# A change to a kernel

A Trainium2 kernel in Tile. Each change is traced through the code before it is run; then its result is given, and at the end why.

## The inputs

From the reference program:

~~~python
D_MODEL = 1024
BATCH = 1
SEQ = 512
DEPTH = 1
GRID_W = 64
D_MIX = D_MODEL
EPS = 1e-6
CONV_W = 256
CONV_K = 3
NA_HEADS = 4
NA_DH = 64
NA_W = NA_HEADS * NA_DH
NA_KH = 8
NA_KW = 16
GDN_HEADS = 4
GDN_DK = 128
GDN_DV = 128
GDN_W = GDN_HEADS * GDN_DV
GDN_CONV_K = 3
GDN_CHUNK = 64
GDN_QKV = 2 * GDN_HEADS * GDN_DK + GDN_W
IN_SPLITS = (CONV_W, CONV_W, CONV_W, NA_W, NA_W, NA_W, GDN_QKV, GDN_W, 2 * GDN_HEADS, 2 * GDN_HEADS)
D_IN = 3 * CONV_W + 3 * NA_W + GDN_QKV + GDN_W + 4 * GDN_HEADS
N_GROUPS = 4
EXPERTS_PER_GROUP = 8
N_EXPERTS = N_GROUPS * EXPERTS_PER_GROUP
TOP_K = 2
D_EXPERT = 512
MOE_BLOCK = 256
CHUNK = 64
HEAD_DIM = 64
N_HEADS_FOX = 8
N_HEADS_CHUNK = 8
WIDTH_FOX = N_HEADS_FOX * HEAD_DIM
WIDTH_CHUNK = N_HEADS_CHUNK * HEAD_DIM
LEFT_CHUNKS = 8
BAND_CHUNKS = LEFT_CHUNKS + 1
REL_CLIP = 128
Q_BLOCK = 128
D_FF = 2816
CONV_WIDTH = 3
LN_EPS = 1e-5
N_MOD = 6
PROJ_COLS = sum(PROJ_SIZES)
_drawn_inputs = setup_inputs
def setup_inputs(seed=0):
    out = dict(first_inputs(seed))
    for name, value in second_inputs(seed + 1).items():
        if name != "x":
            out[name + "_2"] = value
    return out
def setup_inputs(seed=0):
    import zlib
    import numpy as np
    out = dict(_drawn_inputs(seed))
    spreads = {}
    factors = {'norm_mix_w': 4.857,
     'norm_ffn_w': 15.078,
     'na_rpb': 50.373,
     'gdn_a_log': 2.99,
     'gdn_norm_w': 41.841,
     'router_group_b': 64.0,
     'router_expert_b': 64.0,
     'rel_bias_2': 5.837,
     'conv_b_2': 8.0,
     'b_ada_2': 6.537,
     'ln1_b_2': 5.416,
     'ln2_b_2': 5.681}
    for name, (base, spread) in spreads.items():
        noise = np.random.default_rng([zlib.crc32(name.encode()), seed]).standard_normal(out[name].shape)
        drawn = base * np.exp(spread * noise) if base else spread * noise
        out[name] = __import__('jax').numpy.asarray(drawn.astype(out[name].dtype))
    for name, factor in factors.items():
        out[name] = (out[name] * factor).astype(out[name].dtype)
    return out
~~~

## The kernel

This version passes the check below. Parts that the changes do not touch are left out, as marked.

~~~python
import math
from contextlib import ExitStack, contextmanager
import concourse.bass as bass
import concourse.tile as tile
from concourse import bass_utils, mybir
from concourse._compat import with_exitstack
F32 = mybir.dt.float32
F32R = mybir.dt.float32r
BF16 = mybir.dt.bfloat16
I32 = mybir.dt.int32
AF = mybir.ActivationFunctionType
OP = mybir.AluOpType
AX = mybir.AxisListType
P = 128
T = 512
D = 1024
KT = D // P
NTT = T // P
NEG = -1.0e30
CAP = 64
NE = 32
NS, NS2, NS3 = 3, 5, 2
XLAG = 2
NPRE = 4
NOV = 2
# ... lines 26 to 42 stand in the diff
WB = 4
LEAD = 12.0
LA = 4
AE = (0, 0, 1, 1)
QB, PTB, NCB = 12, 4, 4
NR = T // CAP - 1
# ... lines 49 to 58 left out
def order_tiles(spec):
    c, out = {}, []
    for ch in spec:
        i = c[ch] = c.get(ch, -1) + 1
        out.append(("g", "kqv".index(ch), i) if ch in "kqv" else ("c", i // 3, i % 3) if ch == "c" else (ch, i, 0))
    return out
TILES = order_tiles(ORD)
_COLS = {}
# ... lines 67 to 73 stand in the diff
_ROWS = {}
_n = 0
for _name, _w in (("dtb", 8), ("alog", 8), ("rbias", 36), ("bf", 8), ("iota", 32), ("e512", 32)):
    _ROWS[_name] = (_n, _n + _w)
    _n += _w
NROW = _n
_CM = {n: i for i, n in enumerate(("LT", "GT", "LE", "GE", "L16", "L32", "L64"))}
NCM = len(_CM)
class Plan:
    def __init__(self):
        self.st, self.now, self.at = [], 0.0, {}
    def add(self, prio, gen, after=0.0):
        self.st.append([prio, len(self.st), self.now + after, gen, ()])
        self.st.sort(key=lambda s: s[:2])
    def done(self, name, after=0.0):
        self.at[name] = self.now + after
    def run(self):
        while self.st:
            best, soon = None, 1e9
            for s in self.st:
                if any(n not in self.at for n in s[4]):
                    continue
                r = max([s[2]] + [self.at[n] for n in s[4]])
                if r <= self.now:
                    best = s
                    break
                soon = min(soon, r)
            if best is None:
                assert soon < 1e9, [(s[0], s[4]) for s in self.st]
                self.now = soon
                continue
            c = next(best[3], None)
            if c is None:
                self.st.remove(best)
            elif isinstance(c[0], str):
                best[4], best[2] = c, self.now
            else:
                self.now += c[0]
                best[2], best[4] = self.now + c[1], ()
def run_all(*gens):
    for g in gens:
        for _ in g:
            pass
@with_exitstack
def kernel_body(ctx: ExitStack, tc: tile.TileContext, a: dict, out, dbg=None, stop=99):
    nc = tc.nc
    PSUM = bass.MemoryType.PSUM
    def open_pool(name, stack=None, **kw):
        s = ExitStack() if stack is None else stack
        return s, s.enter_context(tc.tile_pool(name=name, bufs=1, reuse_waits="tile", **kw))
    const = ctx.enter_context(tc.tile_pool(name="const", bufs=1))
    stream = ctx.enter_context(tc.tile_pool(name="stream", bufs=NS))
    ps = ctx.enter_context(tc.tile_pool(name="ps", bufs=8, space=PSUM))
    small = ctx.enter_context(tc.tile_pool(name="small", bufs=3))
    dpool = ctx.enter_context(tc.tile_pool(name="rows_dram", bufs=1, space=bass.MemoryType.DRAM))
    uid = [0]
    def nm(s):
        uid[0] += 1
        return f"{s}_{uid[0]}"
    def bank():
        return ps.tile([P, 512], F32, tag="b", name=nm("b"))
    def wtile(src, pool=None, tag="ws"):
        kw = {"xs": {"bufs": 2}, "kg": {"bufs": 1}, "we": {"bufs": NE4}}.get(tag, {})
        t = (pool or stream).tile([P, 2048], F32, tag=tag, name=nm(tag), **kw)
        n = 1
        for x in src.shape[1:]:
            n *= x
        v = t[:, :n]
        if len(src.shape) == 4:
            v = v.rearrange("p (a b c) -> p a b c", a=src.shape[1], b=src.shape[2])
        elif len(src.shape) == 3:
            v = v.rearrange("p (a b) -> p a b", a=src.shape[1])
        nc.sync.dma_start(v, src)
        return v
    def mm(o, l, r, start, stop):
        nc.tensor.matmul(o, l, r, start=start, stop=stop)
    def stt(o, i0, s, i1, op0, op1, **kw):
        return nc.vector.scalar_tensor_tensor(o, i0, s, i1, op0=op0, op1=op1, **kw)
    def tt(o, i0, i1, op, eng=None):
        (eng or nc.vector).tensor_tensor(o, i0, i1, op)
    def ts_(o, i0, s1, s2, op0, op1=None, eng=None):
        if op1 is None:
            (eng or nc.vector).tensor_scalar(o, i0, s1, None, op0=op0)
        else:
            (eng or nc.vector).tensor_scalar(o, i0, s1, s2, op0=op0, op1=op1)
    def f32v(x):
        return x.bitcast(F32)
    ENG = (mybir.EngineType.PE, mybir.EngineType.DVE, mybir.EngineType.Activation)
# ... lines 162 to 165 left out
    def in_order(chain=True, ENG=ENG):
        traced = nc.cur_bb.bb.instructions
        last = traced[-1]
        yield
        n = next(k for k in reversed(range(len(traced))) if traced[k] is last) + 1
        prev = {}
        for i in reversed(traced[:n]):
            if i.engine in ENG and i.engine not in prev:
                prev[i.engine] = i
                if len(prev) == len(ENG):
                    break
        for i in traced[n:]:
            if i.engine in ENG:
                if i.engine in prev:
                    order(i, prev[i.engine])
                if chain:
                    prev[i.engine] = i
# ... lines 183 to 188 left out
    ident = const.tile([P, P], F32, name="ident")
    ones = const.tile([P, P], F32, name="ones")
# ... lines 191 to 195 left out
    def col(n, i=None, w=1):
        s, e = _COLS[n]
        return cols[:, s:e] if i is None else cols[:, s + i:s + i + w]
# ... lines 199 to 206 left out
    def row_dram(colv, n, pool, scale=1.0):
        tp = bank()
        nc.tensor.transpose(tp[0:n, 0:colv.shape[0]], colv, ident)
        t = pool.tile([n, P], F32, name=nm("rt"))
# ... lines 211 to 247 left out
    def square(pool, t):
        s_ = pool.tile([P, T], F32, tag="sq", name=nm("sq"), bufs=3)
# ... lines 250 to 260 left out
        for _ in range(3):
# ... lines 262 to 264 left out
    def split(hi, lo, src, leng=None):
        nc.scalar.copy(hi, src)
        tt(lo, src, f32v(hi), OP.subtract, leng)
    class Act:
        def __init__(self, pool, n, tag, bufs):
            self.hi, self.lo = [], []
            for _ in range(n):
                self.hi.append(pool.tile([P, T], F32R, tag=tag, name=nm(tag), bufs=bufs))
                self.lo.append(pool.tile([P, T], F32R, tag=tag, name=nm(tag), bufs=bufs))
    def wsplit(pool, src, shape, bufs, leng=None):
# ... lines 275 to 302 left out
        nc.scalar.activation(t1, t1, AF.Exp, scale=-1.0)
# ... lines 304 to 314 left out
    def c2(name, shape=(P, T), dt=F32):
        return CN.tile(list(shape), dt, tag="t2", name=nm(name), bufs=8)
    def c4(name, shape, dt=F32R):
        return c4p[1].tile(list(shape), dt, tag="w4", name=nm(name), bufs=2 * NW)
    def csplit(src, shape, leng=None):
# ... lines 320 to 325 left out
        nc.scalar.activation(t, x, AF.Tanh, scale=0.5)
# ... lines 327 to 336 left out
    def ada(pool, wname, mod, b, w=None):
        w = wtile(a[wname][b]) if w is None else w
        for j in range(2):
            sc = pool.tile([P, D], BF16, tag="adascr", name=nm("adascr"))
# ... lines 341 to 362 left out
        def tile(shape, dt, tag=None, name=None, bufs=None):
            return ht(tag or name, dt)
# ... lines 365 to 375 left out
    def begin_front():
# ... lines 377 to 413 left out
        rs = small.tile([P, NTT], F32, tag="rs", name=nm("rs"), bufs=2)
# ... lines 415 to 475 left out
            ada_next.append((wn_, md, b, wtile(a[wn_][b]) if wn_ != "c2" else None))
# ... lines 477 to 479 left out
        for _ in range(n):
# ... lines 481 to 496 left out
    def nat_out():
# ... lines 498 to 506 left out
        for jp in range(2):
            nv = ht("nv").rearrange("p (j f) -> p j f", j=2)
            for i in range(2):
                src = nvd[:, 16 * (2 * jp + i):16 * (2 * jp + i) + 16, :].rearrange("r c f -> c r f")
# ... lines 511 to 537 left out
        nc.scalar.activation(o, src, AF.Copy, scale=taps[1])
# ... lines 539 to 547 left out
    def post_nqk(i, o):
        t = na["qk"[i % 2]][i // 2] = c2("nqk")
        nc.scalar.activation(t.rearrange("p (c r) -> p r c", r=8), o.rearrange("p (r c) -> p r c", r=8), AF.Copy,
                             scale=(1.0 if i % 2 else 0.125))
# ... lines 552 to 558 left out
    def post_kqv2(kind, h, cv):
# ... lines 560 to 574 left out
        sc = 1.0 if kind == 0 else float(P)
# ... lines 576 to 599 left out
    def na_units():
# ... lines 601 to 603 left out
        def finish(x):
# ... lines 605 to 613 left out
            for t in range(t0, t1 + 1):
                d_, s_ = PT[t][:, (i - first[t]) * P:(i - first[t] + 1) * P], tp[:, (t - t0) * P:(t - t0 + 1) * P]
# ... lines 616 to 637 left out
        for h in range(4):
# ... lines 639 to 641 left out
            PT = [ht("PT") for _ in range(4)]
# ... lines 643 to 681 left out
    def prep(h):
        C = hs[h]
# ... lines 684 to 718 left out
        X = F1.tile([64, 16, 16], F32, tag="Xb", name=nm("Xb"), bufs=1)
# ... lines 720 to 728 left out
        XT = F1.tile([64, 16, 16], F32, tag="XbT", name=nm("XbT"), bufs=1)
# ... lines 730 to 745 left out
    def levels(h):
        C = hs[h]
        for n in ("L16", "L32", "L64"):
            bt = []
            for d in range(2):
# ... lines 751 to 753 left out
                BT = ht4("BT")
# ... lines 755 to 757 left out
            for d in range(2):
                X, XT, BT = C["X"][d], C["XT"][d], bt[d]
# ... lines 760 to 770 left out
                    nc.tensor.transpose(o[:, c * P:(c + 1) * P], C["X"][d][:, c], ident)
# ... lines 772 to 776 left out
    def scan(h):
        C = hs[h]
        Y = C["Y"]
        yield from need("v%d" % h)
        oN = ht4("oN")
        S = [None, None]
# ... lines 783 to 816 left out
                    Sn = F1.tile([P, P], F32, tag="S%d" % d, name=nm("S"), bufs=2)
# ... lines 818 to 854 left out
    def chain(*gs):
        for g_ in gs:
            yield from g_
# ... lines 858 to 918 left out
    def na_all():
        yield from need("m%d" % ORD.rindex("n"))
        yield 0.0, 2.0
        for _ in na_units():
            yield 1.5, L_NA
    with in_order(False, (mybir.EngineType.SP,)):
# ... lines 925 to 928 left out
        plan.run()
# ... lines 930 to 935 left out
    moe = ExitStack()
    stream2 = moe.enter_context(tc.tile_pool(name="stream2", bufs=NS2, reuse_waits="tile"))
    moe, M = open_pool("moe", moe)
# ... lines 939 to 942 left out
    class C2:
        @staticmethod
        def tile(shape, dt, tag=None, name=None, bufs=None):
            return c2(tag or name, shape, dt)
# ... lines 947 to 964 stand in the diff
    m0, M0 = open_pool("moe0")
    wr = M0.tile([P, KT, 64], F32, name="wr")
    nc.sync.dma_start(wr, a["w_r"])
    msk = M0.tile([P, P], F32, name="msk")
    nc.sync.dma_start(msk, a["cmat"][:, 1, :])
    codes = M0.tile([P, NR + 2, NE], F32, name="codes")
    nc.sync.dma_start(codes.rearrange("p r e -> p (r e)"), a["codes"].broadcast_to([P, (NR + 2) * NE]))
    xt = [M.tile([P, 4, T], F32, tag="xs", name=nm("xt"), bufs=2) for _ in range(2)]
# ... lines 973 to 975 left out
    xb = big.rearrange("p a b -> p (a b)").rearrange("p (j f) -> p j f", j=NTT)
    xsum = RunSum(C2, KT)
# ... lines 978 to 983 left out
    def x1_turn(m):
        tp = bank()
        for j in range(NTT):
            nc.tensor.transpose(tp[:, j * P:(j + 1) * P], xt[m][:, j * P:(j + 1) * P], ident)
        for jp in range(2):
            src = tp[:, jp * 256:jp * 256 + 256].rearrange("p (j f) -> p j f", j=2)
            d_ = xb[:, 2 * jp:2 * jp + 2, m * P:(m + 1) * P]
            if jp or m >= KT - XLAG:
# ... lines 992 to 997 stand in the diff
                w = st["wo"] if m == 0 else wtile(a["w_outT"][m // 2])
            wh, wl = wo_ahead.pop(0) if wo_ahead else csplit(w[:, m % 2], [P, KT, P])
            o = proj_T(wh, wl, yA, KT, KO)
            stt(xt[m], o, mods[:, 16 + m:17 + m], xt[m], OP.mult, OP.add)
            xsum.add(square(C2, xt[m]))
        if m == 0:
            with in_order(False):
                sel = M0.tile([P, 36], F32, name="sel")
                tt(sel, ident[:, 0:36], ident[:, 64:100], OP.add)
                stt(ab[:, 8:16], mods[:, 32:40], 1.0, col("nffn"), OP.add, OP.mult)
                pc = bank()
                for k in NT8:
                    mm(pc[:, 0:36], mods[:, 24 + k:25 + k].to_broadcast([P, P]), wr[:, k, 0:36], k == 0, k == KT - 1)
                lg0 = M0.tile([P, 36], F32, name="lg0")
                tt(lg0, pc[:, 0:36], row("rbias"), OP.add)
                tt(wr, wr, ab[:, 8:16][:, :, None].to_broadcast([P, KT, 64]), OP.mult)
                nc.sync.dma_start(G2, row_dram(mods[:, 40:48], 8, C2).broadcast_to([P, D]))
        if m >= XLAG:
# ... lines 1016 to 1021 stand in the diff
        for m in range(KT - XLAG, KT):
            x1_turn(m)
        dump("x1n", xb)
        m0.close()
        moe.close()
        ya.close()
# ... lines 1028 to 1033 stand in the diff
    for j in range(NTT):
        mm(pt[:, j * 36:(j + 1) * 36], pls[:, j * P:(j + 1) * P], sel, True, True)
    lg = M0.tile([P, NTT, 36], F32, name="lg")
    tt(lg, pt[:, :144].rearrange("p (j e) -> p j e", j=NTT), rs[:, :, None].to_broadcast([P, NTT, 36]), OP.mult)
# ... lines 1038 to 1043 stand in the diff
    def bcl(x, w):
        return x.to_broadcast([P, NTT, w])
    def first_max(vals, w, mx, oh):
        nc.vector.tensor_reduce(mx[:, :, 0], vals, axis=AX.X, op=OP.max)
        t = s3("fm", w)
        idx = s3("ix")
        io = row("iota")[:, None, :w].to_broadcast([P, NTT, w])
        tt(t, vals, bcl(mx, w), OP.is_lt)
        stt(t, t, 1000.0, io, OP.mult, OP.add)
        nc.vector.tensor_reduce(idx[:, :, 0], t, axis=AX.X, op=OP.min)
        tt(oh, io, bcl(idx, w), OP.is_equal)
# ... lines 1055 to 1059 left out
    ts_(pen, og, 1.0, -NEG, OP.subtract, OP.mult)
    tt(el.rearrange("p j (q e) -> p (j q) e", q=4), lg[:, :, 4:36].rearrange("p j (q e) -> p j q e", q=4),
       pen.rearrange("p j q -> p (j q)")[:, :, None].to_broadcast([P, NTT * 4, 8]), OP.add)
# ... lines 1063 to 1067 left out
    Ab = M0.tile([P, NTT, 32], BF16, name="Ab")
    tt(Ab, A1, A2, OP.add)
    ltb = M0.tile([P, P], BF16, name="ltb")
    nc.vector.tensor_copy(ltb, msk)
    onb = M0.tile([P, P], BF16, name="onb")
    nc.vector.tensor_copy(onb, ones)
# ... lines 1074 to 1080 left out
    key = s3("key", 32)
    tt(key, pr_[:, :128].rearrange("p (j e) -> p j e", j=NTT),
       row("e512")[:, None, :].to_broadcast([P, NTT, 32]), OP.add)
    for i, A in enumerate((A1, A2)):
        t = s3("kt", 32)
# ... lines 1086 to 1152 stand in the diff
        nc.gpsimd.indirect_dma_start(out=yd[:, :], out_offset=bass.IndirectOffsetOnAxis(ap=ri[:np_, h:h + 1], axis=0),
                                     in_=Y[:np_], in_offset=None, bounds_check=2 * T - 1, oob_is_err=False)
    seq, nis = list(WSEQ), [0]
# ... lines 1156 to 1163 stand in the diff
        if c != "x":
            seq.append(c)
        pool, tag = {"s": (stream, "ws"), "t": (stream2, "ws2"), "u": (st3[0], "ws3"), "x": (M, "xs"), "k": (M, "kg"),
                     "e": (EX, "we")}[c]
        return wtile(src, pool, tag)
    def wexp(src):
        return ahead.pop(0) if ahead else issue(src)
# ... lines 1171 to 1175 left out
    def order_w(us_):
        for i, u in enumerate(us_):
            for q in range(2):
                yield from wreq(u, q)
            if i:
                yield from wreq(us_[i - 1], 2)
        yield from wreq(us_[-1], 2)
    def static(e):
        return lambda: [[a[n][e, q] for q in range(2)] for n in ("ew1", "ew3", "ew2")]
# ... lines 1185 to 1193 stand in the diff
        nc.vector.tensor_reduce(pg[:, :, 0], eg4, axis=AX.X, op=OP.add)
        nc.vector.reciprocal(pg, pg)
        gt = M.tile([P, 2, NTT], F32, name="gt")
        ex = s3("ex")
        tt(ex, m2, m1, OP.subtract)
# ... lines 1199 to 1202 left out
        tt(gt[:, 0, :], pg[:, :, 0], dn[:, :, 0], OP.mult)
        tt(gt[:, 1, :], gt[:, 0, :], ex[:, :, 0], OP.mult)
        dump("K", K)
        dump("gt", gt)
    def expert(xs, sl, u, wexp=wexp):
        n = sl.stop - sl.start
        r = [slice(0, n), slice(P - n, P)]
        b = [bank(), bank()]
        for kh in range(2):
            w1, w3 = [wexp(x) for x in wreq(u, kh)]
            for i in range(4):
                k = 4 * kh + i
                mm(b[0][r[0], :], xs[:, k, sl], w1[:, i, :], k == 0, k == KT - 1)
                mm(b[1][r[1], :], xs[:, k, sl], w3[:, i, :], k == 0, k == KT - 1)
            if kh == 0:
                yield
        s_, g_ = c2("sil", (n, 512)), c2("ge", (n, 512))
        nc.scalar.activation(s_, b[0][r[0], :], AF.Silu)
        tt(g_, s_, b[1][r[1], :], OP.mult)
        yield
        tp = bank()
        for k in range(4):
            nc.tensor.transpose(tp[:, k * n:(k + 1) * n], g_[:, k * P:(k + 1) * P], ident[0:n, 0:n])
        gT = c2("gT", (P, 4 * n)).rearrange("p (k s) -> p k s", k=4)
        nc.scalar.copy(gT.rearrange("p k s -> p (k s)"), tp[:, :4 * n])
        yield
        b = [bank(), bank()]
        w2s = wreq(u, 2)
        for kh in range(2):
            w2 = wexp(w2s[kh])
            for i in range(2):
                k = 2 * kh + i
                for q in range(2):
                    mm(b[q][r[q], :], gT[:, k, :], w2[:, i, q * 512:(q + 1) * 512], k == 0, k == 3)
        yield [b[q][r[q], :] for q in range(2)]
# ... lines 1238 to 1248 stand in the diff
            tt(Y[r, f_], b[q], G2[r, f_], OP.mult)
    def evac_y(b, Yh, Yl, gsl, r, leng):
        for q in range(2):
            y, f_ = c2("y")[r], slice(q * 512, (q + 1) * 512)
            stt(y, b[q], gsl[r], G2[r, f_], OP.mult, OP.mult)
            split(Yh[r, f_], Yl[r, f_], y, leng)
    def scatter(Yh, Yl, S, js=range(NTT)):
        for j in js:
            for q in range(2):
                f_ = slice(q * 512, (q + 1) * 512)
                b = bank()
                mm(b, S[:, j * P:(j + 1) * P], Yh[:, f_], True, False)
                mm(b, S[:, j * P:(j + 1) * P], Yl[:, f_], False, True)
                tt(xb[:, j, f_], xb[:, j, f_], b, OP.add)
# ... lines 1263 to 1265 left out
                            max_val=NE - 1, engines=(mybir.EngineType.SP,))
        return [[a[n][bass.ds(ev, 1), q].rearrange("o p a b -> (o p) a b") for q in range(2)]
                for n in ("ew1", "ew3", "ew2")]
    late = []
    def results(u, b):
# ... lines 1271 to 1279 stand in the diff
        if "Y" not in ps_:
            ps_["Y"] = out_tile()
        evac(b, ps_["Y"], r)
        if r.stop == P:
            send(ps_["Y"], made[ps_["grp"]][2]["ri"], ps_["h"])
# ... lines 1285 to 1293 stand in the diff
            h(0)
            x = expert(u["xs"](), u["sl"], u)
            next(x)
            h(1)
            if prev:
                next(prev[1])
            h(2)
            next(x)
            h(3)
            if prev:
                results(prev[0], next(prev[1]))
                if "after" in prev[0]:
                    prev[0]["after"]()
            prev = u, x
        end(prev)
    def listing():
        with tc.issue_after(last[0].ins):
            cntf = M0.tile([P, NE], F32, name="cntf")
            nc.vector.tensor_copy(cntf, pr_[:, 128:160])
            ones_r = M0.tile([P, NR * NE], F32, name="ones_r")
            nc.vector.memset(ones_r, 1.0)
            where = M0.tile([P, NR + 2, NE], F32, name="where")
            fl = M0.tile([P, NR, NE], F32, name="fl")
            for r in range(NR):
                ts_(fl[:, r, :], cntf, float(CAP * (r + 1)), None, OP.is_gt)
            two, one, nt, no = [M0.tile([P, NE], F32, name="l%d" % i) for i in range(4)]
# ... lines 1320 to 1326 left out
            ts_(nt, nt, -2.0, float(NSG + 2 * NOV + 1), OP.mult, OP.add)
            tt(nt, nt, two, OP.mult)
            ex1 = M0.tile([P, NE], F32, name="ex1")
            ts_(ex1, no, -float(NSG + 1), 0.0, OP.add, OP.max)
# ... lines 1331 to 1333 left out
            ts_(ex1, where[:, 0, :], float(NSG), None, OP.is_gt)
            stt(where[:, 1, :], where[:, 0, :], 1.0, ex1, OP.add, OP.mult)
            tt(fl[:, 0, :], fl[:, 0, :], two, OP.subtract)
            flf = fl.rearrange("p r e -> p (r e)")
            run = M0.tile([P, NR * NE], F32, name="run")
            nc.vector.tensor_tensor_scan(run, ones_r, flf, 0.0, OP.mult, OP.add)
            stt(where[:, 2:, :].rearrange("p r e -> p (r e)"), run, float(NB), flf, OP.add, OP.mult)
            entc = M0.tile([P, 1], F32, name="entc")
            wf_ = where.rearrange("p r e -> p (r e)")
            stt(wf_, wf_, col("pos1"), codes.rearrange("p r e -> p (r e)"), OP.is_equal, OP.mult, accum_out=entc)
            nc.vector.tensor_copy(olist, bc_rows(entc, 1)[:, :P])
            oef = M0.tile([P, P], F32, name="oef")
# ... lines 1346 to 1380 stand in the diff
                evac(next(x), Y, slice(0, CAP))
                send(Y, ix["ri"], 0, CAP)
    groups = [[{"w": static(e), "n": CAP} for e in range(NPRE)]]
    for p0 in seq_g:
        g_ = []
        for p in range(p0, min(p0 + 4, NB)):
            if p < NSG:
                g_.append({"w": lambda p=p: dyn(p), "n": CAP})
# ... lines 1389 to 1411 stand in the diff
        at = 0
        pairs = [{"grp": n, "h": h} for h in range(2)]
        for i, u in enumerate(g_):
            u["xs"] = lambda n=n: made[n][0]
# ... lines 1416 to 1429 stand in the diff
            t = EX.tile([P, 2048], F32, tag="we", name=nm("yb"), bufs=NE4).rearrange("p (i f) -> p i f", i=2)
            nc.gpsimd.dma_start(t, yd.rearrange("(i j p) f -> j p i f", i=2, j=NTT)[j])
            ts.append(t)
        yield
        for j in range(NTT):
            for i in range(2):
# ... lines 1436 to 1463 stand in the diff
        nc.sync.dma_start(t, a[n].broadcast_to([P, D]))
        return t
    def mrow(pool, c, n):
        t = pool.tile([P, D], F32, name=nm(n))
        for i in range(2):
            nc.scalar.copy(t[:, i * 512:(i + 1) * 512], bc_rows(c[:, 4 * i:4 * i + 4]))
        return t
    def sc1(n, bufs=4):
        return small.tile([P, 1], F32, tag=n, name=nm(n), bufs=bufs)
# ... lines 1473 to 1475 left out
    def turned(act, us, A, B, pool, j0=0, share=9):
        n = len(us) * P
        w_ = slice(j0 * P, j0 * P + n)
        for k in NT8:
            tp = bank()[:, :n]
            for j, u in enumerate(us):
                nc.tensor.transpose(tp[:, j * P:(j + 1) * P], u[:, k * P:(k + 1) * P], ident)
            t = pool.tile([P, n], F32, tag="ntmp", name=nm("ntmp"), bufs=3)
            nc.scalar.activation(act.hi[k][:, w_], tp, AF.Identity, scale=A[:, k:k + 1], bias=B[:, k:k + 1])
            ts_(t, tp, A[:, k:k + 1], B[:, k:k + 1], OP.mult, OP.add)
            tt(act.lo[k][:, w_], t, f32v(act.hi[k][:, w_]), OP.subtract, None if k % share == share - 1 else nc.gpsimd)
# ... lines 1487 to 1489 left out
    if stop <= 4:
        run_all(scatter(*late.pop()))
        dump("x2n", xb)
# ... lines 1493 to 1520 left out
    def scaled(j):
        nmu, v, _ = sums[j]
# ... lines 1523 to 1528 left out
    NG = 8
    wcnt, w2ahead = [0], {}
    def w2_split(i):
        if i % 2 == 0:
            st["w2"] = wtile(a["w_in2T"][i // 2])
        wcnt[0] += 1
        return wsplit(B2, st["w2"][:, i % 2], (KT, P), WB, nc.gpsimd if wcnt[0] % 3 == 0 else None)
    def tile_T(i):
        wh, wl = w2ahead.pop(i, None) or w2_split(i)
        return proj_T(wh, wl, hB, KT)
    v1w = []
    v1p = [[bank() for _ in range(2)] for _ in range(2)]
    def v1_split(hf, w, leng):
        for kp in range(4):
            wh = YA.tile([P, 2, 256], F32R, tag="yA", name=nm("v1"), bufs=16)
            wl = YA.tile([P, 2, 256], F32R, tag="yA", name=nm("v1"), bufs=16)
            split(wh, wl, w[:, 2 * kp:2 * kp + 2], leng)
            v1w.append((wh, wl))
            yield
    def v1_mm(js):
        for hf in range(2):
            for k in NT8:
                wh, wl = [x[:, k % 2] for x in v1w[4 * hf + k // 2]]
                for j in js:
                    t = slice(j * P, (j + 1) * P)
                    for n, (x_, w_) in enumerate(((hB.hi, wh), (hB.lo, wh), (hB.hi, wl))):
                        nc.tensor.matmul(v1p[hf][j // 2][:, j % 2 * 256:j % 2 * 256 + 256], x_[k][:, t], w_,
                                         start=k == 0 and n == 0 and j % 2 == 0, stop=k == KT - 1 and n == 2,
                                         skip_group_check=True)
                if k % 2:
# ... lines 1559 to 1566 stand in the diff
        dram = b2.enter_context(tc.tile_pool(name="dram", bufs=1, space=bass.MemoryType.DRAM))
        x2d = dram.tile([P, NTT, D], F32, name="x2d")
        lf = B2.tile([P, NTT, 8], F32, name="lf")
        cum = B2.tile([P, NTT, 8], F32, name="cum")
        bx, BX = open_pool("BX")
        tr_ = {}
        def get(c):
            if c not in tr_:
                if c in "ABD":
                    tr_[c] = v1_mm({"A": [0], "B": [1], "D": [2, 3]}[c])
# ... lines 1577 to 1580 left out
        for c in SEQ1.split():
            if len(c) == 2:
                {"S": lambda t: run_all(scatter(*last2, [t])), "B": begin, "M": moments, "R": root, "C": scaled}[c[0]](int(c[1]))
            elif c == "s":
                next(s_, None)
# ... lines 1586 to 1588 left out
            else:
                next(get(c), None)
        assert all(next(g_, 0) == 0 for g_ in tr_.values())
    nc.scalar.activation(rx, rx, AF.Sqrt)
# ... lines 1593 to 1606 left out
    def proj_v(br):
# ... lines 1608 to 1614 left out
        for hf in range(2):
            wv = wtile(a["w_v2"][br, hf])
# ... lines 1617 to 1688 left out
    def attention():
# ... lines 1690 to 1716 left out
        for br in (1, 0):
            q = qkv[br]
            for hp in range(4):
                nb, PT = [], []
                for hh in range(2):
                    h = 2 * hp + hh
                    n_ = BA.tile([P, T], F32, tag="ncb", name=nm("ncb"), bufs=NCB)
                    if br == 0:
                        r_ = q["cum"].rearrange("o (j h p) -> o h j p", j=NTT, p=P)[:, h]
# ... lines 1726 to 1729 left out
                    PT.append(BA.tile([P, 1280], F32, tag="PT", name=nm("PT"), bufs=PTB))
# ... lines 1731 to 1763 left out
        for i, _ in enumerate(main):
# ... lines 1765 to 1817 left out
    def mm_tok(o, act, k, j, wh, wl, first, last_):
        s_ = slice(j * P, (j + 1) * P)
# ... lines 1820 to 1823 left out
        t = pool.tile([P, 512], F32, tag="gt", name=nm("gt"), bufs=2)
# ... lines 1825 to 1875 left out
    def up_half(w, o, pair):
        s_ = slice(256 * pair, 256 * pair + 256)
# ... lines 1878 to 1939 left out
    def gf_tile():
        ngf[0] += 1
        if ngf[0] % (16 + NG) < 16:
            return B2.tile([P, T], F32R, tag="hB", name=nm("gf"), bufs=16)
        return B2.tile([P, T], F32R, tag="gate", name=nm("gf"), bufs=NG)
# ... lines 1945 to 1998 left out
    with in_order():
        for j in range(NTT):
            for i, wh, wl in ws:
                mm_tok(o[j], gf, i, j, wh, wl, False, i == NH - 1)
            y = xb[:, j, halves[1]]
            stt(y, o[j], 1.0, y, OP.mult, OP.add, accum_out=s2[:, j, 1:2])
            nmu, v = spread(B6, xb[:, j], [s2[:, j, i:i + 1] for i in range(2)])
            t = B6.tile([P, D], F32, tag="un", name=nm("un"), bufs=2)
            stt(t, xb[:, j], nmu, lng, OP.add, OP.mult)
            root_(v)
            nc.vector.reciprocal(v, v)
            for h_ in halves:
                stt(xb[:, j, h_], t[:, h_], v, lnb[:, h_], OP.mult, OP.add)
                nc.sync.dma_start(out[j][:, h_], xb[:, j, h_])
    b2.close()
def layout(i):
    import numpy as np
    f = np.float32
    A = lambda n: np.asarray(i[n])
    def ftile(w):
        k, n = w.shape
        return w.reshape(k // P, P, n // P, P).transpose(2, 1, 0, 3)
    def slab(t, n=2):
        m = t.shape[0]
        return t.reshape(m // n, n, *t.shape[1:]).transpose(0, 2, 1, 3, 4)
    def fcol(v):
        return v.reshape(-1, P).T
    r = {}
    r["xT"] = A("x")[0].T.reshape(KT, P, T).transpose(1, 0, 2)
    keyc = (np.arange(P) // 64 * 512 + np.arange(P) % 64)[:, None]
    cv = {"c": fcol(A("c")[0]), "c2": fcol(A("c_2")[0]), "nmix": fcol(A("norm_mix_w")[0]),
          "nffn": fcol(A("norm_ffn_w")[0]), "bada": fcol(A("b_ada")[0]), "bada2": fcol(A("b_ada_2")[0]),
# ... lines 2031 to 2037 stand in the diff
          "iota": np.arange(32).astype(f),
          "e512": (512 * np.arange(32)).astype(f)}
    r["pat"] = (np.arange(256) // 64 * 512 + np.arange(256) % 64).astype(f)[None]
    r["codes"] = (512 * np.arange(NE)[None] + CAP * np.array([0, 1] + list(range(1, NR + 1)))[:, None]).astype(f).reshape(1, -1)
    r["rows"] = np.concatenate([rv[n] for n in _ROWS])[None]
    r["tokr"] = np.arange(1, T + 1).astype(f)[None]
    pi, ji = np.arange(P)[:, None], np.arange(P)[None, :]
    x_ = pi ^ ji
    mats = [pi == ji, pi < ji, pi > ji, pi <= ji, pi >= ji] + [(x_ >= s) & (x_ < 2 * s) & (pi > ji) for s in (16, 32, 64)]
    r["cmat"] = np.stack(mats, axis=1).astype(f)
    r["eye"] = np.broadcast_to(np.eye(16, dtype=f), (64, 16, 16))
    for n, w, c in (("wada", "w_ada", "c"), ("wada2", "w_ada_2", "c_2")):
        t = A(w)[0].T.reshape(48, P, D)
        if n == "wada":
            t = t[[i for k in range(8) for i in (k, 8 + k)] + list(range(16, 48))]
        r[n] = t.reshape(24, 2, P, D).transpose(0, 2, 1, 3)
    r["crow"], r["crow2"] = A("c"), A("c_2")
    w = A("w_in")[0]
    CB, CC, CX, NQ, NK, NV, GQ, GK, GV, GZ, GA = 0, 256, 512, 768, 1024, 1280, 1536, 2048, 2560, 3072, 3584
    r["w_nv"] = w[:, NV:NV + 256].reshape(KT, P, 256).transpose(1, 0, 2)
    r["w_gab"] = w[:, GA:GA + 16].reshape(KT, P, 16).transpose(1, 0, 2)
    st = {"n": lambda i, _: (NQ, NK)[i % 2] + 128 * (i // 2), "g": lambda k, h: (GK, GQ, GV)[k] + 128 * h,
          "c": lambda j, w_: (CC, CX, CB)[w_] + 128 * j, "z": lambda h, _: GZ + 128 * h}
    starts = [st[t](x, y) for t, x, y in TILES]
    r["w_inT"] = slab(ftile(np.concatenate([w[:, s:s + P] for s in starts], axis=1)))
    r["w_outT"] = slab(ftile(A("w_out")[0]))
    rpb = A("na_rpb")[0]
    cidx = np.arange(64)
# ... lines 2066 to 2118 left out
~~~

## The check

Each version is built for the chip and then run in the instruction-level simulator with its race detector on. The run must end, and the outputs must be finite and agree with the reference within bounds. A version can fail by a data race, a semaphore race, a deadlock, NaN or inf, wrong values, a read of memory that it has not written, or a refusal by the build. The simulator fills memory that was never written with NaN and refuses most reads of bytes that still belong to an earlier tile. Tile gives a tile its slot at its first write; tiles of one tag take their slots in the order in which the code first writes them, while other ready work may be reordered; a deadlock over slots is found when the kernel is built.

## Change 1, to the kernel above

~~~diff
--- before.py
+++ after.py
@@ -26,17 +26,15 @@
 NSG = NE - NPRE - NOV
 NB = NSG + 2 * NOV
 seq_g = [0, 4, NSG - 2, 8, NSG + 2, 12, 16, 20]
-NLOOP = 6
-LASTP = 22
 NE4 = 4
-NLATE = 28
-WSEQ = "tttttkxssseeee"
-U_AT = (15, 16)
-PLAN_F = {0: [(0, 0, 0, 0), (0, 1, 1, 0), (1, 1, 1, 1), (1, 1, 1, 1)],
+NLATE = 38
+WSEQ = "tttttkssseeee"
+ONEHOT = 3
+PLAN_F = {0: [(0, 0, 0, 0), (0, 0, 0, 0), (1, 0, 1, 0), (2, 2, 2, 2)],
           4: [(1, 0, 1, 0), (0, 0, 0, 0), (1, 1, 1, 1), (1, 1, 1, 1)],
           3: [(1, 0, 1, 0), (1, 1, 1, 1), (1, 1, 1, 1)],
           1: [(1, 1, 0, 4)]}
-SEQ1 = ("S0 B0 S1 M0 B1 R0 S2 M1 C0 B2 R1 S3 M2 C1 B3 R2 " + "a " * 9 + "M3 C2 R3 C3 s s s s " + "A b " * 9 + "B d " * 9 +
+SEQ1 = ("S0 B0 S1 M0 B1 R0 S2 M1 C0 s s B2 R1 S3 M2 C1 s s B3 R2 " + "a " * 9 + "M3 C2 R3 C3 s s s s " + "A b " * 9 + "B d " * 9 +
         "w " + "D " * 9)
 W2A = (8, 9, 10)
 SHARE = 3
@@ -67,7 +65,7 @@
 _n = 0
 for _name, _w in (("c", 8), ("c2", 8), ("nmix", 8), ("nffn", 8), ("bada", 48), ("bada2", 48), ("conva", 6),
                   ("gconv", 36), ("gnorm", 1),
-                  ("cw2", 132), ("cb2", 44), ("keycol", 2), ("pos1", 1)):
+                  ("cw2", 132), ("cb2", 44), ("keycol", 2), ("pos1", 1), ("rt", 24)):
     _COLS[_name] = (_n, _n + _w)
     _n += _w
 NCOL = _n
@@ -947,18 +945,12 @@
     K = M.tile([P, 2, NTT], F32, name="K")
     ud = dpool.tile([T, D], F32, name="ud")
     yd = dpool.tile([2 * T, D], F32, name="yd")
-    rt = M.tile([P, NTT, 2, 2], F32R, name="rt")
-    rtg = M.tile([P, NTT, 2, 4], F32R, name="rtg")
+    rt = M.tile([P, NTT, 2, 9], BF16, name="rt")
     tokr = M.tile([P, T], F32, name="tokr")
     nc.sync.dma_start(tokr, a["tokr"].broadcast_to([P, T]))
-    for j in range(NTT):
-        for r_ in (rt, rtg):
-            for i in range(2):
-                ts_(r_[:, j, i, 0:1], col("pos1"), float(P * j), None, OP.add)
-                ts_(r_[:, j, i, 1:2], col("pos1"), 0.0, float(T * i), OP.mult, OP.add)
+    nc.scalar.copy(rt[:, :, :, 0:3], col("rt").rearrange("p (j i n) -> p j i n", j=NTT, i=2))
     olist = M.tile([P, P], F32, name="olist")
     oint = M.tile([P, 2, P], I32, name="oint")
-    kco = M.tile([P, NB // 2], F32, name="kco")
     G2 = M.tile([P, D], F32, name="G2")
     pat = M.tile([P, 256], F32, name="pat")
     nc.sync.dma_start(pat, a["pat"].broadcast_to([P, 256]))
@@ -992,6 +984,8 @@
                 nc.scalar.copy(d_, src)
             else:
                 nc.vector.tensor_copy(d_, src)
+    def rows_out(m0_, m1_):
+        nc.sync.dma_start(ud.rearrange("(j p) f -> p j f", p=P)[:, :, m0_ * P:m1_ * P], xb[:, :, m0_ * P:m1_ * P])
     for m in range(KT + XLAG):
         if m < KT:
             if m % 2 == 0:
@@ -1016,6 +1010,8 @@
             x1_route(m - XLAG)
             if m < KT:
                 x1_turn(m - XLAG)
+                if m == KT - 1:
+                    rows_out(0, KT - XLAG)
     rs = small.tile([P, NTT], F32, tag="rs", name=nm("rs"), bufs=2)
     rsqrt(rs, xsum.cols(), 1.0 / D, 1e-6)
     if stop <= 2:
@@ -1028,6 +1024,12 @@
         c4p[0].close()
         cmn.close()
         return
+    def parts(n, x):
+        r_ = small.tile([P, NTT, 2], F32, tag="prt", name=nm("prt"))
+        for i in range(3):
+            nc.gpsimd.tensor_copy(rt[:, :, :, n + i], r_ if i else x)
+            if i < 2:
+                tt(r_, r_ if i else x, rt[:, :, :, n + i], OP.subtract, nc.gpsimd)
     pls = c2("pls")
     nc.scalar.copy(pls, pl)
     pt = bank()
@@ -1038,6 +1040,8 @@
     tt(lg, lg, lg0[:, None, :].to_broadcast([P, NTT, 36]), OP.add)
     for m in range(KT - XLAG, KT):
         x1_turn(m)
+    rows_out(KT - XLAG, KT)
+    parts(3, rs[:, :, None].to_broadcast([P, NTT, 2]))
     dump("lg", lg)
     def s3(n, w=1, pool=M0):
         return pool.tile([P, NTT, w], F32, name=nm(n))
@@ -1086,67 +1090,65 @@
         tt(t, key, A, OP.mult)
         nc.vector.tensor_reduce(K[:, i, :], t, axis=AX.X, op=OP.add)
     def group(p0):
-        sl = M.tile([P, 256], F32, tag="slots", name=nm("slots"), bufs=1)
+        sl = c2("slots", (P, 256))
         tt(sl.rearrange("p (b s) -> p b s", b=4), olist[:, p0:p0 + 4][:, :, None].to_broadcast([P, 4, CAP]),
            pat[:, None, 0:CAP].to_broadcast([P, 4, CAP]), OP.add)
-        return make_xs(sl, 1 if p0 == NSG + 2 else 2, rtg if p0 == seq_g[-1] else rt)
+        return make_xs(sl, 1 if p0 == NSG + 2 else 2)
     ya.close()
     c4p[0].close()
     ex_, EX = open_pool("ex", side="right")
     xg = [EX.tile([P, D], F32, name="xg%d" % h) for h in range(2)]
     for h in range(2):
         nc.gpsimd.memset(xg[h], 0.0)
-    y_first = [EX.tile([P, D], F32, tag="y", name=nm("y"), bufs=2)]
-    for j in range(NTT):
-        for i in range(2):
-            f_ = slice(i * 512, (i + 1) * 512)
-            u = c2("xr")
-            nc.scalar.activation(u, xb[:, j, f_], AF.Copy, scale=rs[:, j:j + 1])
-            nc.scalar.dma_start(ud[j * P:(j + 1) * P, f_], u)
+    oh_ = [EX.tile([P, NTT, 256], BF16, name="oh%d" % i) for i in range(2)]
     def evac_x(o, b, m):
         A, B = ab[:, 8 + m:9 + m], mods[:, 24 + m:25 + m]
         if m % 2:
             nc.scalar.activation(o, b, AF.Identity, scale=A, bias=B)
         else:
             ts_(o, b, A, B, OP.mult, OP.add)
-    def make_xs(slots, nh=2, r_=None, np_=P):
+    def make_xs(slots, nh=2, n=9, np_=P):
         xs = M.tile([P, KT, 256], F32, tag="xs", name=nm("xs"), bufs=2)
         ix = {}
-        return xs, fill_xs(slots, xs, nh, r_ or rt, np_, ix), ix
+        return xs, fill_xs(slots, xs, nh, n, np_, ix), ix
     last = [None]
-    def fill_xs(slots, xs, nh, r_, np_, ix):
+    def fill_xs(slots, xs, nh, n, np_, ix):
         w = nh * P
-        oh = [EX.tile([P, NTT, 256], F32R, tag="oh", name=nm("oh"), bufs=2) for _ in range(2)]
         for j in range(NTT):
             for i in range(2):
-                ts_(oh[i][:, j, :w], slots[:, :w], K[:, i, j:j + 1], None, OP.is_equal)
+                ts_(oh_[i][:, j, :w], slots[:, :w], K[:, i, j:j + 1], None, OP.is_equal)
         yield
-        n = r_.shape[3]
         b = bank()[:, :2 * n].rearrange("p (h n) -> p h n", h=2)
         for h in range(nh):
             for j in range(NTT):
                 for i in range(2):
-                    mm(b[:, h], oh[i][:, j, h * P:(h + 1) * P], r_[:, j, i], j == 0 and i == 0, j == NTT - 1 and i == 1)
-        sc = small.tile([P, 2, n], F32, tag="sc", name=nm("sc"), bufs=2)
+                    mm(b[:, h], oh_[i][:, j, h * P:(h + 1) * P], rt[:, j, i, :n], j == 0 and i == 0, j == NTT - 1 and i == 1)
+        sc = small.tile([P, 3, 2], F32, tag="sc", name=nm("sc"))
         e = small.tile([P, 2], F32, tag="se", name=nm("se"), bufs=2)
         gi = small.tile([P, 2], I32, tag="gi", name=nm("gi"), bufs=2)
         ri = M.tile([P, 2], I32, tag="ri", name=nm("ri"), bufs=3)
-        nc.vector.tensor_copy(sc[:, :nh], b[:, :nh])
-        ts_(e[:, :nh], sc[:, :nh, 0], 0.0, 4096.0, OP.is_equal, OP.mult)
-        stt(gi[:, :nh], sc[:, :nh, 0], -1.0, e[:, :nh], OP.add, OP.add)
-        tt(e[:, :nh], e[:, :nh], sc[:, :nh, 1], OP.add)
-        last[0] = stt(ri[:, :nh], sc[:, :nh, 0], -1.0, e[:, :nh], OP.add, OP.add)
-        ix["ri"], ix["sc"] = ri, sc
+        dg = M.tile([P, 2, P], F32, tag="dg", name=nm("dg"), bufs=1)
+        nc.vector.tensor_reduce(sc[:, 0, :nh], b[:, :nh, 0:2], axis=AX.X, op=OP.add)
+        ts_(e[:, :nh], sc[:, 0, :nh], 0.0, 4096.0, OP.is_equal, OP.mult)
+        stt(gi[:, :nh], sc[:, 0, :nh], -1.0, e[:, :nh], OP.add, OP.add)
         for h in range(nh):
             nc.gpsimd.indirect_dma_start(out=xg[h][:np_], out_offset=None, in_=ud[:, :],
                                          in_offset=bass.IndirectOffsetOnAxis(ap=gi[:np_, h:h + 1], axis=0),
                                          bounds_check=T - 1, oob_is_err=False)
+        nc.vector.tensor_reduce(sc[:, 1, :nh], b[:, :nh, 3:6], axis=AX.X, op=OP.add)
+        for h in range(nh):
+            ts_(dg[:, h], ident, sc[:, 1, h:h + 1], None, OP.mult)
+        tt(e[:, :nh], e[:, :nh], b[:, :nh, 2], OP.add)
+        last[0] = stt(ri[:, :nh], sc[:, 0, :nh], -1.0, e[:, :nh], OP.add, OP.add)
+        if n > 6:
+            nc.vector.tensor_reduce(sc[:, 2, :nh], b[:, :nh, 6:9], axis=AX.X, op=OP.add)
+        ix["ri"], ix["sc"] = ri, sc
         yield
         for m in NT8:
             b = bank()[:, :256]
             w = (nh - 1) * P + np_
             for h in range(nh):
-                nc.tensor.transpose(b[:, h * P:h * P + np_], xg[h][:np_, m * P:(m + 1) * P], ident[:np_, :np_])
+                mm(b[:, h * P:h * P + np_], xg[h][:np_, m * P:(m + 1) * P], dg[:np_, h, :np_], True, True)
             evac_x(xs[:, m, :w], b[:, :w], m)
             yield
     def send(Y, ri, h, np_=P):
@@ -1156,8 +1158,6 @@
     ahead, st3 = [], [None]
     def issue(src, skip=""):
         nis[0] += 1
-        if nis[0] in U_AT:
-            seq.insert(0, "u")
         skip += "e" if nis[0] > 6 * NE - NLATE else ""
         i = next(i for i, c in enumerate(seq) if c not in skip)
         c = seq.pop(i)
@@ -1185,9 +1185,10 @@
     wq = order_w([{"w": static(e)} for e in range(NPRE)])
     for _ in WSEQ:
         ahead.append(issue(next(wq)))
-    xs, fill0, ix = make_xs(pat)
-    for _ in range(6):
-        next(fill0)
+    xl = M.tile([P, KT, 256], F32, tag="xs", name="xl", bufs=2)
+    made = {0: make_xs(pat, n=6)}
+    next(made[0][1])
+    next(made[0][1])
     with tc.issue_after(last[0].ins):
         tt(eg4, gl, bcl(gmx, 4), OP.subtract)
         nc.scalar.activation(eg4, eg4, AF.Exp)
@@ -1238,11 +1239,9 @@
     def slot_side(sc):
         S = c2("S", dt=F32R)
         ts_(S, tokr, sc[:, 0:1], None, OP.is_equal)
-        gsl = small.tile([P, 1], F32, tag="gsl", name=nm("gsl"))
-        tt(gsl, sc[:, 2:3], sc[:, 3:4], OP.add)
-        return S, gsl
+        return S, sc[:, 2:3]
     def out_tile():
-        return y_first.pop() if y_first else EX.tile([P, D], F32, tag="y", name=nm("y"), bufs=2)
+        return EX.tile([P, D], F32, tag="y", name=nm("y"), bufs=3)
     def evac(b, Y, r):
         for q in range(2):
             f_ = slice(q * 512, (q + 1) * 512)
@@ -1271,9 +1270,9 @@
         ps_, r = u["pair"], u["rows"]
         if u["last"]:
             if "Y" not in ps_:
-                ps_["S"], ps_["Y"] = slot_side(made[ps_["grp"]][2]["sc"][:, ps_["h"]]), \
-                    [EX.tile([P, D], F32R, tag="y" if ps_["h"] else "oh", name=nm("Yp"), bufs=2) for _ in range(2)]
-            evac_y(b, *ps_["Y"], ps_["S"][1], r, None if ps_["h"] else nc.gpsimd)
+                ps_["S"], ps_["Y"] = slot_side(made[ps_["grp"]][2]["sc"][:, :, ps_["h"]]), \
+                    [EX.tile([P, D], F32R, tag="y", name=nm("Yp"), bufs=3) for _ in range(2)]
+            evac_y(b, *ps_["Y"], ps_["S"][1], r, nc.gpsimd if u["last"] < ONEHOT else None)
             if r.stop == P:
                 late.append((*ps_["Y"], ps_["S"][0]))
             return
@@ -1285,9 +1284,8 @@
     def run(us_):
         prev = None
         def end(p):
-            if p[0]["last"]:
-                nc.scalar.activation(small.tile([P, 1], F32, tag="warm", name=nm("warm")), ones[:, 0:1], AF.Sqrt)
             next(p[1])
+            nc.scalar.activation(small.tile([P, 1], F32, tag="warm", name=nm("warm")), ones[:, 0:1], AF.Sqrt)
             results(p[0], next(p[1]))
         for u in us_:
             h = u.get("hook", lambda i: None)
@@ -1346,35 +1344,25 @@
             ts_(oef, olist, 1.0 / 512, -0.5 + 1.0 / 1024, OP.mult, OP.add)
             nc.vector.tensor_copy(oint[:, 0, :], oef)
             ts_(oint[:, 1, 0:1], run[:, NR * NE - 1:NR * NE], float(NB), None, OP.add)
-            for i in range(2):
-                r = slice(CAP * i, CAP * i + CAP)
-                ts_(kco[r], olist[r, 0:NB].rearrange("p (n i) -> p i n", i=2)[:, i], col("keycol", 0)[r], -512.0 * i,
-                    OP.add, OP.add)
             dump("olist", olist)
             dump("oint", oint[:, 0, :])
     def rows_():
         listing()
         m0.close()
         st3[0] = moe.enter_context(tc.tile_pool(name="stream3", bufs=NS3, reuse_waits="tile"))
-        for i in range(2):
-            g_ = small.tile([P, NTT], F32, tag="gr", name=nm("gr"))
-            nc.scalar.copy(rtg[:, :, i, 2], gt[:, i, :])
-            tt(g_, gt[:, i, :], f32v(rtg[:, :, i, 2]), OP.subtract)
-            nc.vector.tensor_copy(rtg[:, :, i, 3], g_)
-    def beyond(nxt_us):
-        for src, _ in zip(order_w(nxt_us), range(len(WSEQ) - 1)):
-            ahead.append(issue(src, "u"))
+        parts(6, gt.rearrange("p i j -> p j i"))
+    def beyond():
         if a.get("_over", True):
             nov = nc.values_load(oint[0:1, 1, 0:1], min_val=NB, max_val=NB + 2 * T // CAP - 1)
             with tc.For_i(NB, nov, 1) as it:
                 u = {"w": dyn(it)}
                 kb = small.tile([P, 1], F32, tag="gsl", name=nm("kb"))
                 nc.vector.tensor_copy(kb, olist[:, bass.ds(it, 1)])
-                sl = M.tile([P, 256], F32, tag="slots", name=nm("sl"), bufs=1)
+                sl = c2("sl", (P, 256))
                 ts_(sl, pat, kb, None, OP.add)
-                xo, fill, ix = make_xs(sl, 1, None, CAP)
-                run_all(fill)
-                x = expert(xo, slice(0, CAP), u, lambda src: wtile(src, st3[0], "ws3"))
+                ix = {}
+                run_all(fill_xs(sl, xl, 1, 9, CAP, ix))
+                x = expert(xl, slice(0, CAP), u, lambda src: wtile(src, st3[0], "ws3"))
                 for _ in range(3):
                     next(x)
                 Y = out_tile()
@@ -1389,23 +1377,15 @@
             elif (p - NSG) % 2 == 0:
                 g_.append({"w": lambda p=p: dyn(p), "n": P})
         groups.append(g_)
-    made = {0: (xs, fill0, ix)}
     def hook(g_, i):
         def steps(q):
-            if g_ == 0 and i == 0:
-                if q == 2:
-                    run_all(made[0][1])
-                if q == 3:
-                    rows_()
-                return
             if i == 0 and q == 1:
                 run_all(made[g_][1])
             k = g_ + 1
-            n = PLAN_F[len(groups[g_]) if g_ else 0][i][q]
-            if k < len(groups) and n:
+            if k < len(groups):
                 if k not in made:
                     made[k] = group(seq_g[k - 1])
-                for _ in range(n):
+                for _ in range(PLAN_F[len(groups[g_]) if g_ else 0][i][q]):
                     next(made[k][1], None)
         return steps
     for n, g_ in enumerate(groups):
@@ -1416,14 +1396,16 @@
             u["sl"] = slice(at, at + u["n"])
             u["rows"] = slice(at % P, at % P + u["n"])
             u["pair"] = pairs[at // P]
-            u["last"] = n == len(groups) - 1
             u["hook"] = hook(n, i)
             at += u["n"]
+    flat_us = [u for g_ in groups for u in g_]
+    for i, u in enumerate(flat_us):
+        u["last"] = max(0, (i - (len(flat_us) - 2 * ONEHOT)) // 2 + 1)
     def zero_rows():
         z = out_tile()
         nc.gpsimd.memset(z, 0.0)
-        for h in range(2):
-            send(z, made[len(groups) - 1][2]["ri"], h)
+        for u in flat_us[-2 * ONEHOT::2]:
+            send(z, made[u["pair"]["grp"]][2]["ri"], u["pair"]["h"])
     def come_back():
         ts = []
         for j in range(NTT):
@@ -1436,28 +1418,27 @@
                 stt(xb[:, j], ts[j][:, i], gt[:, i, j:j + 1], xb[:, j], OP.mult, OP.add)
             yield
     back = come_back()
-    def last_hook(i):
+    def last_hook(i, h):
         def steps(q):
-            if i == 0 and q == 1:
-                run_all(made[len(groups) - 1][1])
-            if i == 2 and q > 1 or i == 3 and q < 2:
+            h(q)
+            if i == 2 and q > 2 or i == 3 and q < 3:
                 next(back)
-            if i == 3:
+            if i % 2:
                 if not q:
                     st["S"] = scatter(*late.pop())
                 next(st["S"])
         return steps
-    flat_us = [u for g_ in groups for u in g_]
-    n0 = sum(len(g_) for g_ in groups[:1 + NLOOP])
     for i in range(4):
-        flat_us[i - 4]["hook"] = last_hook(i)
+        flat_us[i - 4]["hook"] = last_hook(i, flat_us[i - 4]["hook"])
+    flat_us[-8]["after"] = zero_rows
+    flat_us[-7]["after"] = lambda: next(back)
+    rows_()
+    run_all(made[0][1])
+    beyond()
+    seq[:0] = "x" + "u" * NS3
+    M.tile([P, KT, 256], F32, tag="xs", name="xl2", bufs=2)
     with in_order():
-        run(flat_us[:n0])
-    beyond(flat_us[n0:])
-    flat_us[-7]["after"] = zero_rows
-    flat_us[-5]["after"] = lambda: next(back)
-    with in_order():
-        run(flat_us[n0:])
+        run(flat_us)
     run_all(back)
     def drow(pool, n):
         t = pool.tile([P, D], F32, name=nm(n))
@@ -1559,8 +1540,7 @@
                     yield
     with in_order():
         wv = [wtile(a["w_v2"][1, hf]) for hf in range(2)]
-        run_all(v1_split(0, wv[0], nc.gpsimd))
-        s_ = v1_split(1, wv[1], None)
+        s_ = chain(v1_split(0, wv[0], nc.gpsimd), v1_split(1, wv[1], None))
         moe.close()
         b2, B2 = open_pool("B2")
         hB = Act(B2, KT, "hB", 16)
@@ -2031,7 +2011,11 @@
           "conva": fcol(A("conv_a_w")[0].reshape(-1)), "gconv": fcol(A("gdn_conv_w")[0].reshape(-1)),
           "gnorm": fcol(A("gdn_norm_w")[0]), "cw2": fcol(A("conv_w_2")[0].reshape(-1)),
           "cb2": fcol(A("conv_b_2")[0]), "keycol": np.concatenate([keyc, keyc + 1024], axis=1).astype(f),
-          "pos1": (np.arange(P) + 1.0).astype(f)[:, None]}
+          "pos1": (np.arange(P) + 1.0).astype(f)[:, None],
+          "rt": np.stack([np.arange(1, T + 1).reshape(NTT, 1, P).repeat(2, 1) // 256 * 256,
+                          np.arange(1, T + 1).reshape(NTT, 1, P).repeat(2, 1) % 256,
+                          np.array([0, T])[None, :, None] + np.zeros((NTT, 2, P))],
+                         axis=-1).transpose(2, 0, 1, 3).reshape(P, 24).astype(f)}
     r["cols"] = np.concatenate([cv[n] for n in _COLS], axis=1)
     rv = {"dtb": A("gdn_dt_bias")[0].reshape(-1), "alog": A("gdn_a_log")[0].reshape(-1),
           "rbias": np.concatenate([A("router_group_b")[0], A("router_expert_b")[0]]), "bf": A("b_f_2")[0],
~~~

### Trace

**1. Hunks in order.**
- Constants: `WSEQ` loses its `x` (13 entries), `ONEHOT = 3`, new `PLAN_F[0]` and `SEQ1`.
- `_COLS` gains `rt`, 24 wide, and layout builds it.
- `rt` becomes BF16 `[P,4,2,9]`; `rtg` and `kco` go.
- `rows_out` sends raw `xb` to `ud`; `parts` makes three-way BF16 splits.
- `slots` moves to the c2 pool. `oh_` is two fixed BF16 tiles. `y` has 3 buffers.
- `fill_xs` gains `dg`, and matmuls by a diagonal replace the transposes.
- `slot_side`, `results` and `zero_rows` handle six late units.
- `beyond` runs before all groups and uses `xl`.
- `v1_split` for half 0 is spread through `SEQ1`.

**2. Column `rt`.** The three stacked arrays are (4,2,128); after `transpose(2, 0, 1, 3)` the shape is (128,4,2,3), so 24 columns. The rearrange `(j i n)` agrees. Token 1 gives 0,1; token 300 gives 256,44; token 512 gives 512,0. The third is 0 or 512. Every value has at most 8 significant bits, so BF16 is exact. Name and width are in both `_COLS` and `cv`.

**3. `parts`.** For i=0, `rt[...,n]` takes x, then `r_ = x - rt`. For i=1, it copies `r_` and subtracts in place. For i=2, it copies the rest. The operands are SBUF on GpSimd, which is legal. `parts(3, rs...)` follows `rsqrt(rs...)`. `parts(6, ...)` reads `gt` as `p j i`, matching `rt[:, j, i]`. Three BF16 pieces carry about an fp32 mantissa.

**4. Is any `rt` column read unwritten?** `made = {0: make_xs(pat, n=6)}` makes the matmul read `rt[:, j, i, :6]`: columns 0-2 from the copy, 3-5 from `parts(3)`. Columns 6-8 are written in `rows_()`, before `beyond` and every n=9 fill. `sc[:, 2]` stays unwritten for group 0, but only late units read it. Closed by `if n > 6`.

**5. `ud`.** At m=7 the branch has just run `x1_turn(5)`, so turns 0..5 are done and `rows_out(0, 6)` sends columns 0..767. Turns 6 and 7 follow, then `rows_out(6, 8)`. The gathers come later in the code, and `ud` is a pool tile, so Tile tracks the DRAM dependency. The SBUF operand keeps partitions in dim 0.

**6. Scaling in `fill_xs`.** `ud` is unscaled. `dg[:, h] = ident * sc[:, 1, h]` gives `xg.T @ diag(rs)`, equal to the old pre-scaled transpose. Both operands are fp32. For an empty slot the factor is 0; could 0 × stale make NaN? `nc.gpsimd.memset(xg[h], 0.0)` covers both tiles, and later stale rows are old finite tokens. Closed.

**7. PSUM of the slot matmul.** `b` is 2n ≤ 18 columns. Group h=0 ends before h=1 starts, so the Trainium skill's PSUM rule about `first_mm` clearing the whole bank harms no open sum. Both operands are BF16. `tt(e, e, b[:, :nh, 2])` has one PSUM input and runs on VectorE. The reductions write fp32. The order matters: `gi` uses e=4096 for empties before 512·i is added; `ri` uses it after. Token t gives t-1+512i; an empty gives at least 4095, beyond 1023. Correct.

**8. Fixed `oh_`, `dg`, `xg`.** For a four-unit group, step 1 of the next fill comes at q=0 of unit 0 and rewrites `oh_`; the current group's slot matmul was step 2, earlier. At q=1 `run_all(made[g_][1])` finishes the current fill, then q=2 rewrites `dg` and `xg`. For the one-unit group `(1, 1, 0, 4)`, q=1 also does `run_all` first. Tile orders the overwrites behind those reads, and no read of the old contents comes later in the code.

**9. Unit counts.** NSG=26, NB=30. Groups have 4, 4,4,3,4,1,4,4,4 units, 32 in all. `last`: i=25 gives -1+1=0; 26,27 give 1; 28,29 give 2; 30,31 give 3. Units 26 and 27 are pair h=1 of group 7; the others are group 8. Neither pair is split.

**10. `zero_rows`.** It runs after results(24), during unit 25, and needs `made[8][2]["ri"]`. Unit 24 of group 7 runs `(1,0,1,0)`: step 1 at q=0, step 2 at q=2, so `ri` exists. `ri` has 3 buffers. `come_back` starts after results(25), when pair (24,25) has been sent; the late rows hold zeros. Correct.

**11. Can three `y` slots deadlock?** Y(24,25) is written in unit 25, then z. Yh1 takes the third in unit 27; Yl1 takes whichever of Y or z is released, both sends being already issued. Unit 29 scatters pair 1 in q=0..3, and results(28) writes Yh2, Yl2 after h(3). One y slot is free and the others are freed by those matmuls. Unit 31 repeats this for pair 2. `scatter` has a yield in left-out lines; the earlier four `next` calls from one unit fit one yield per j. `late` holds one entry at each pop and one for `last2`. No cycle.

**12. `xs` slots.** First writes: xt0, xt1, xs0 in `run_all(made[0][1])`, `xl` in the loop, the `x` weight, then xs1. The `x` weight is issue 14, consumed in unit 2. xs1 is first written at unit 3 q=0, so it can take that slot while xs0 is live. `xl2` is never written, hence takes no slot by the first-write rule. Had `xl` been skipped, the order still works.

**13. Weight order.** Thirteen ahead tiles: u0 q0,q1; u1 q0,q1; u0 w2; u2 q0 and one of q1. The run consumes u0 kh0, kh1, u1 kh0, kh1, u0 w2, u2: same order. `stream3` opens in `rows_()`, before `u` enters `seq`. The last `e` is issue 154, the second w2 tile of unit 24, consumed in unit 25; `come_back` asks for `we` in unit 26. No cycle.

**14. c2 pressure.** `group(0)` is now made in unit 0 and its `slots` is read at unit 2 q=0. Between lie sil, ge, gT, sil, ge: five more tiles against eight slots. A late S plus y, gT, sil and ge also leaves free slots.

**15. `beyond` early.** Inside the loop `sl`, `ri`, `sc`, Y and ws3 have room beside group 0's one `ri`. `dg[:64, 0, :64]` and `xg[0][:64]` agree in shape. The rows are disjoint from other groups, so the order of overflow does not alter `yd`.

**16. Late gates.** `made[...]["sc"][:, :, h]` is [P,3]; `sc[:, 0:1]` is the token, `sc[:, 2:3]` the gate from columns 6:9. `sc` has 3 buffers and groups 7 and 8 are the last two. The GpSimd split touches only SBUF.

**17. Space.** EX: one-hots 8192 → 4096 bytes, y 8192 → 12288; equal. M swaps 1024 of slots for 1024 of `dg`. Small pools grow by tens of bytes, cols by 96. The total cannot be formed from the printed lines.

**18. `SEQ1`.** `s` occurs 2+2+4=8 times, and the two splits yield 4+4. All precede the first `A`, which reads `v1w[0..7]`. yA needs 16 tiles of 16.

**19. Weighing.** No fault was found. The riskiest new access is the n=6 read of a partly written `rt`, closed by `rt[:, j, i, :n]`. The early overflow loop with `xl` is next, closed by first-write slot order. Left-out lines and the space total keep some doubt. The forecast is a pass.

Verdict before the run: it passes the check (chance of passing: 77 in 100).

### Result

The version passed the check. It also gave the right result on a Trainium2 chip.

## Why change 1 passed

A near version deadlocked:

~~~text
DeadlockException: Deadlock detected!
Tile xs_1018_4443 (needed by I-4444, InstDMACopy from kernel.py::143) is waiting for a slot of tag 'xs' of pool 'moe' (bufs=2); all of that tag's slots are held by xs_940_4001, xs_991_4304.
Tile we_1069_4676 (needed by I-4677, InstDMACopy from kernel.py::143) is waiting for a slot of tag 'we' of pool 'ex' (bufs=4); all of that tag's slots are held by we_1060_4631, we_1065_4647, we_1066_4653, we_939_3998.
If the tiles on a line above must be live at the same time, raise bufs= for their tag or give some of them another tag.
  line 2097, in kernel: with _tile.TileContext(nc) as tc:
~~~

From that version to this one:

~~~diff
--- before.py
+++ after.py
@@ -31,5 +31,6 @@
 WSEQ = "tttttkssseeee"
 ONEHOT = 3
-PLAN_F = {4: [(1, 0, 1, 0), (0, 0, 0, 0), (1, 1, 1, 1), (1, 1, 1, 1)],
+PLAN_F = {0: [(0, 0, 0, 0), (0, 0, 0, 0), (1, 0, 1, 0), (2, 2, 2, 2)],
+          4: [(1, 0, 1, 0), (0, 0, 0, 0), (1, 1, 1, 1), (1, 1, 1, 1)],
           3: [(1, 0, 1, 0), (1, 1, 1, 1), (1, 1, 1, 1)],
           1: [(1, 1, 0, 4)]}
@@ -1385,5 +1386,5 @@
                 if k not in made:
                     made[k] = group(seq_g[k - 1])
-                for _ in range(PLAN_F[len(groups[g_])][i][q]):
+                for _ in range(PLAN_F[len(groups[g_]) if g_ else 0][i][q]):
                     next(made[k][1], None)
         return steps
~~~

The easiest place to break is tag `xs`, with `bufs=2`. Group 0's tile is read until unit 3. The one `x` weight is issue 14, the last `w3` tile of unit 2, asked for after `h(2)`.

In the passing version `PLAN_F[0]` gives unit 2 `(1, 0, 1, 0)`. These are only the one-hot and index steps. Group 1's tile is first written at unit 3, q=0, so the weight finds a free slot and leaves it after unit 2's matmul.

The near version used `PLAN_F[4]` for group 0. Its steps 1 and 2 fall in unit 0, and step 3, the first `evac_x` into group 1's tile, falls at unit 2, q=0, before issue 14. Both slots are then held. The weight waits for group 0's tile, which unit 3 must still read, and unit 3's matmuls stand behind unit 2's under `in_order()`.

The message shows this: `xs_1018_4443`, needed by a DMA, waits for `xs_940_4001` and `xs_991_4304`, likely groups 0 and 1. The `we` line is likely a consequence. The deciding rule, slots granted at first write in code order, is Tile's, and the message confirms the cycle.

The trace in hindsight. The forecast was right. Step 12 decided it: it placed the `x` weight in unit 2 and group 1's first write at unit 3, q=0, which is exactly what the near version reverses.

Step 13 is false in "The last `e` is issue 154". From issue 17 the sequence repeats every 15 as `tttttkssseeeeuu`, so issue 154 is a `t` and the last `e` is issue 149, unit 25's first tile. It is still consumed in unit 25, so that step's conclusion holds.

Step 8's "For a four-unit group" is too wide: group 0 has four units, but `PLAN_F[0]` puts step 1 of the next fill at unit 2, q=0. Group 0's own fill was run to its end before `run(flat_us)`, so that step's conclusion holds too.

Step 11 rested on an unseen yield in `scatter`, and step 13 on the unseen body of `wreq`. The result settles the doubts about space and slot cycles for this build; the chip run also gave right values.

To carry over. When tiles made ahead and streamed weights share a tag, list their first writes in code order against the last read of each tile that then holds a slot, using the step plan of each group.
